# A change to a kernel

A Trainium2 kernel in raw Bass. Each change is traced through the code before it is run; then its result is given, and at the end why.

## The inputs

From the reference program:

~~~python
D_MODEL = 1024
BATCH = 1
SEQ = 1024
DEPTH = 1
HEAD_DIM = 64
ATTN_HEADS = 8
ATTN_W = ATTN_HEADS * HEAD_DIM
CONV_W = 256
MEM_HEADS = 4
MEM_W = MEM_HEADS * HEAD_DIM
MIX_W = ATTN_W + CONV_W + MEM_W
N_MEM = 256
DILATED_PATTERNS = ((128, 1), (512, 4), (2048, 16))
ROPE_THETA = 500000.0
ROT_DIM = HEAD_DIM // 4
CONV_K = 31
FFN_CONV_K = 3
D_FF = 2816
IN_COLS = 3 * ATTN_W + 2 * CONV_W + MEM_W
SPLITS = (ATTN_W, 2 * ATTN_W, 3 * ATTN_W, 3 * ATTN_W + 2 * CONV_W)
NORM_EPS = 1e-6
NEG_INF = -1e30
GRID_W = 64
CTX_LEN = 256
ROPE_THETA_2 = 10000.0
F32 = jnp.float32
A_HEADS = 4
A_QK = HEAD_DIM
A_V = 2 * HEAD_DIM
A_QBLOCK = 128
B_HEADS = 4
B_DK = HEAD_DIM // 2
B_DV = HEAD_DIM
B_GATE_RANK = 16
B_GATE_TAU = 16.0
B_CHUNK = 64
C_HEADS = 4
C_DH = HEAD_DIM
NA_ROWS = 8
NA_COLS = 16
A_WIDTH = A_HEADS * A_V
B_WIDTH = B_HEADS * B_DV
C_WIDTH = C_HEADS * C_DH
MIX_WIDTH = A_WIDTH + B_WIDTH + C_WIDTH
IN_WIDTH = sum(IN_SIZES)
N_GROUPS = 4
EXPERTS_PER_GROUP = 8
TOP_K = 2
def setup_inputs(seed=0):
    out = dict(first_inputs(seed))
    for name, value in second_inputs(seed + 1).items():
        if name != "x":
            out[name + "_2"] = value
    return out
def setup_inputs(seed=0):
    import zlib
    import numpy as np
    out = dict(_drawn_inputs(seed))
    spreads = {}
    factors = {'mix_norm_g': 5.757,
     'mem_norm_g': 8.0,
     'q_norm_g': 8.0,
     'k_norm_g': 8.0,
     'mq_norm_g': 8.0,
     'mk_norm_g': 8.0,
     'conv_dw_b': 4.134,
     'conv_ln_g': 5.199,
     'conv_ln_b': 6.263,
     'ffn_norm_g': 3.53,
     'ffn_dw_b': 3.458,
     'b_mod_2': 2.802,
     'norm1_g_2': 8.0,
     'norm2_g_2': 5.651,
     'diff_lambda_2': 4.728,
     'diff_sub_g_2': 43.133,
     'gla_w_decay_2': 3.892,
     'gla_b_decay_2': 8.0,
     'gla_norm_g_2': 8.0,
     'na_rel_bias_2': 64.0,
     'b_router_group_2': 8.0,
     'b_router_expert_2': 27.761,
     'final_g_2': 8.823}
    for name, (base, spread) in spreads.items():
        noise = np.random.default_rng([zlib.crc32(name.encode()), seed]).standard_normal(out[name].shape)
        drawn = base * np.exp(spread * noise) if base else spread * noise
        out[name] = jnp.asarray(drawn.astype(out[name].dtype))
    for name, factor in factors.items():
        out[name] = (out[name] * factor).astype(out[name].dtype)
    return out
~~~

## The kernel

This version passes the check below. Parts that the changes do not touch are left out, as marked.

~~~python
from contextlib import ExitStack
import numpy as np
import concourse.bass as bass
from concourse import mybir
F32 = mybir.dt.float32
I32 = mybir.dt.int32
U32 = mybir.dt.uint32
U8 = mybir.dt.uint8
ACT = mybir.ActivationFunctionType
ALU = mybir.AluOpType
AX = mybir.AxisListType
P = 128
T = 1024
D = 1024
KD = D // P
NMEM = 256
NCTX = 256
FF = 2816
KF = FF // P
KH = KF // 2
DQ = KH * P
BANK = 512
# ... lines 23 to 35 left out
    def sb(self, name, shape, dt=F32):
        return self.ctx.enter_context(self.nc.sbuf_tensor(f"{self.tag}_{name}", shape, dt))
    def ps(self, name, shape, dt=F32):
        return self.ctx.enter_context(self.nc.psum_tensor(f"{self.tag}_{name}", shape, dt))
    def sem(self, name):
        self.sems.append(self.nc.alloc_semaphore(f"{self.tag}_{name}"))
        return self.sems[-1]
class Steps:
    def __init__(self, eng, sem):
        self.eng, self.sem, self.n, self.i, self.k = eng, sem, 0, None, 0
# ... lines 46 to 65 left out
    def __init__(self, nc, sb, tag, w_dram, K, count, first=0):
        self.dram, self.K, self.count, self.first = w_dram, K, count, first
# ... lines 68 to 82 left out
        for dst, src, sem in self.copies:
            sp.dma_start(dst, src).then_inc(sem, 16)
def attention(nc, tag, cst, pairs, q, keys, v, KT, diff=None, scratch=None, ahead=None):
    out = q
    tiles = T // P
    I = pairs * tiles
# ... lines 89 to 195 left out
                def keep(i, g):
                    t, j = i % tiles, i * ng + g
                    if i % 4 == 0 and i // 4 >= PT and g == 0:
                        act.wait_ge(o_ready, i // 4 - PT + 1)
                    act.wait_ge(t_ready, j + 1)
                    to = groups[g]
                    cuts = [y for y in range(len(to) + 1) if y in (0, len(to)) or to[y][1] != to[y - 1][1] + 1]
                    for a, b in zip(cuts, cuts[1:]):
                        ins = nc.scalar.activation(
                            probT[i // 4 % PT][:, to[a][0], to[a][1]:to[a][1] + b - a, t % 4 * P:(t % 4 + 1) * P],
                            t_banks[j % 2][:, a * P:b * P].rearrange("p (x n) -> p x n", n=P), ACT.Copy)
                    ins.then_inc(t_free, 1)
# ... lines 208 to 229 left out
                def mix(i):
                    a = i % NP
                    if diff is None:
                        dve.wait_ge(p_ready, 2 * i + 2)
                        st.done(V.reciprocal(mixing[:, i, :], den[:, i, :]))
                        V.tensor_tensor(prob[:, a], prob[:, a], mixing[:, i, :].unsqueeze(2).broadcast_to([P, 2, NS]),
                                        ALU.mult).then_inc(d_ready, 1)
                    else:
                        dve.wait_ge(p_ready, 2 * i + 2)
                        st.done(V.reciprocal(mixing[:, i, 0:1], den[:, i, 1:2]))
                        st.done(V.scalar_tensor_tensor(out=mixing[:, i, 1:2], in0=mixing[:, i, 0:1], scalar=diff[0],
                                                       in1=den[:, i, 0:1], op0=ALU.mult, op1=ALU.mult))
                        V.scalar_tensor_tensor(out=prob[:, a, 0, :], in0=prob[:, a, 1, :], scalar=mixing[:, i, 1:2],
                                               in1=prob[:, a, 0, :], op0=ALU.mult, op1=ALU.add).then_inc(d_ready, 1)
# ... lines 244 to 260 left out
    I = pairs * tiles
# ... lines 262 to 366 left out
                def keep(i, u):
                    if i % 4 == 0 and i // 4 >= PT and u == 0:
                        act.wait_ge(o_ready, i // 4 - PT + 1)
                    act.wait_ge(t_ready, 2 * i + u + 1)
                    nc.scalar.activation(probT[:, i // 4 % PT, u, i % 4, :], t_ps[:, u, :], ACT.Copy).then_inc(t_free, 1)
# ... lines 372 to 429 left out
def near_attention(nc, din, cst, q, k, kx, v2, vn, bias, bias_in, scratch, ahead, other, other_den, gain):
    out, v = q, v2[:, :, 512:768]
    pairs, tiles = 2, T // P
    heads, NB_ = 4, bias.shape[1]
    pieces = [(m, x) for m in range(heads) for x in range(2)]
    I = pairs * tiles
# ... lines 436 to 438 left out
    with Phase(nc, "an") as ph:
# ... lines 440 to 447 left out
        rows, eps_sq = ph.sb("rows", [P, heads * TT]), ph.sb("eps_sq", [P, heads * TT])
# ... lines 449 to 451 left out
        vn_in, squared, summed, meaned, rooted, widened, spread_ready, normed = (ph.sem(x) for x in (
            "vn_in", "squared", "summed", "meaned", "rooted", "widened", "spread_ready", "normed"))
        groups = [[(0, x) for x in range(4)], [(1, x) for x in range(4)], [(0, 4), (1, 4)]]
        with nc.Block() as block:
# ... lines 456 to 473 left out
            def _(pe):
                def scores(i):
                    m, t = i // tiles, i % tiles
                    R, C = t // 4, t % 4
# ... lines 478 to 536 left out
                        mm = nc.tensor.transpose(n_ps[:, t * P:(t + 1) * P], sq[:, p, t * P:(t + 1) * P], cst["ident"])
# ... lines 538 to 564 left out
                def keep(i, g):
                    if i % 4 == 0 and i // 4 >= PT and g == 0:
                        act.wait_ge(o_ready, i // 4 - PT + 1)
                    act.wait_ge(t_ready, 3 * i + g + 1)
                    b = i // 4 % PT
                    if g < 2:
                        ins = nc.scalar.activation(probT[:, b, g, i % 4, 0:4 * P], t_ps[:, (3 * i + g) % 2, :], ACT.Copy)
                    else:
                        ins = nc.scalar.activation(probT[:, b, :, i % 4, 4 * P:5 * P],
                                                   t_ps[:, (3 * i + g) % 2, 0:2 * P].rearrange("p (u n) -> p u n", u=2), ACT.Copy)
                    ins.then_inc(t_free, 1)
# ... lines 576 to 628 left out
                def finish(p):
                    m, x = pieces[p]
                    dve.wait_ge(spread_ready, p + 1)
                    half = other[:, m, x * BANK:(x + 1) * BANK]
                    V.scalar_tensor_tensor(out=half, in0=n_ps[:], scalar=gain[:, m:m + 1], in1=half, op0=ALU.mult,
                                           op1=ALU.mult).then_inc(normed, 1)
# ... lines 635 to 660 left out
    pairs = [(4 + 2 * i, 5 + 2 * i) for i in range(5)]
    NP = len(pairs)
    order = [0, 2, 1, 3] + [c for c0, c1 in pairs for c in (c1, c0)]
# ... lines 664 to 671 left out
    half = 15
# ... lines 673 to 689 left out
        diag = spare.rearrange("p (t n) -> p t n", t=TT)
# ... lines 691 to 697 left out
        S = ph.ps("S", [P, T])
# ... lines 699 to 706 left out
        product_done, copied, added, weights_added, tokens_added = (ph.sem(x) for x in (
            "product_done", "copied", "added", "weights_added", "tokens_added"))
# ... lines 709 to 717 left out
        squared, summed, rooted, inverted, heads_ready, step = (ph.sem(s) for s in (
            "squared", "summed", "rooted", "inverted", "heads_ready", "step"))
# ... lines 720 to 1084 left out
                def keep(j):
                    kind, c = tiles[j]
                    dve.wait_ge(tile_done, tile_no(j))
                    if kind == "p":
                        V.tensor_tensor(proj[:, c, :], acc[:, j % 2, :], rstd[:], ALU.mult).then_inc(dve_kept, 1)
                    else:
                        V.tensor_tensor(km[:, c, :], acc[:, j % 2, 0:NMEM], mrstd[:], ALU.mult).then_inc(dve_kept, 1)
# ... lines 1092 to 1163 left out
                    ins = V.tensor_copy(heads[g:g + 8], cst["ident"][g:g + 8, g:g + 8].unsqueeze(2).broadcast_to([8, 8, 64]))
# ... lines 1165 to 1167 left out
                V.tensor_tensor(diag[:], cst["ident"].unsqueeze(1).broadcast_to([P, TT, P]),
                                tok[:].unsqueeze(2).broadcast_to([P, TT, P]), ALU.mult).then_inc(tok_ready, 1)
# ... lines 1170 to 1271 left out
                    V.tensor_tensor(diag[:, 0:2, :], cst["ident"].unsqueeze(1).broadcast_to([P, 2, P]),
                                    mtok[:].unsqueeze(2).broadcast_to([P, 2, P]), ALU.mult).then_inc(mtok_ready, 1)
# ... lines 1274 to 1333 left out
    W = KD * 2 * P
# ... lines 1335 to 1349 left out
        mixed = [hidden[:, 4:8, :], hidden[:, 12:16, :]]
# ... lines 1351 to 1359 left out
        diag = flat[:, 0:T].rearrange("p (t n) -> p t n", t=TT)
# ... lines 1361 to 1370 left out
        done, dve_kept, act_kept, scaled, squared, sum_added, tok_ready, tok_inverted, rstd_ready, step = (ph.sem(s) for s in (
            "done", "dve_kept", "act_kept", "scaled", "squared", "sum_added", "tok_ready", "tok_inverted", "rstd_ready", "step"))
# ... lines 1373 to 1603 left out
                V_.tensor_tensor(diag, cst["ident"].unsqueeze(1).broadcast_to([P, TT, P]),
                                 tok[:].unsqueeze(2).broadcast_to([P, TT, P]), ALU.mult).then_inc(tok_inverted, 1)
# ... lines 1606 to 1666 left out
def down_and_in(nc, din, vecs, cst, h, hidden, V, down_ready, mod, gains, lam_out, pr, pc, v2, vr, h_dram, h_back, ffn_ps):
    tag = "dn"
    a1, ac, a2, shc = gains
    neg_lam, sub_g = lam_out
    TR = TT + 2
    LOW = 7
# ... lines 1673 to 1679 left out
    pairs = [(10, 11), (0, 1), (2, 3), (4, 5), (12, 13), (14, 15), (6, 16)]
    M = len(pairs)
    order = [8, 9] + [c for pair in pairs for c in pair] + [LOW]
    rows = [(0, t) for t in range(TR)] + [(1, t) for t in (TT, TT + 1)] + [(1, t) for t in range(TT)]
    prods = [("h", 8, 1), ("h", 9, 1), ("h", 8, 0), ("h", 9, 0)]
    for m, pair in enumerate(pairs):
# ... lines 1686 to 1690 left out
    NR = 6
# ... lines 1692 to 1696 left out
    with Phase(nc, tag) as ph:
# ... lines 1698 to 1710 left out
        diag = flat[:, 0:T].rearrange("p (t n) -> p t n", t=TT)
# ... lines 1712 to 1727 left out
        down_done, added, turned_b, s14_ready, s2_ready, s3_ready = (ph.sem(s) for s in (
            "down_done", "added", "turned_b", "s14_ready", "s2_ready", "s3_ready"))
# ... lines 1730 to 1734 left out
        swapped = [ph.sem("swapped0"), ph.sem("swapped1")]
        act_kept, c_done, multiplied, summed, squared, sum_added, step = (ph.sem(s) for s in (
            "act_kept", "c_done", "multiplied", "summed", "squared", "sum_added", "step"))
# ... lines 1738 to 1763 left out
        with nc.Block() as block:
# ... lines 1765 to 2005 left out
            def _(act):
# ... lines 2007 to 2037 left out
                for u, (m, a) in enumerate(units):
                    act.wait_ge(multiplied, u + 1)
                    nc.scalar.activation(prod[:, u % 2, :], prod[:, u % 2, :], ACT.Copy,
                                         accum_out=mod[:, m:m + 1, a]).then_inc(summed, 1)
# ... lines 2042 to 2147 left out
                    V_.tensor_tensor(diag[:, 4 * x:4 * x + 4, :], cst["ident"].unsqueeze(1).broadcast_to([P, 4, P]),
                                     t.unsqueeze(2).broadcast_to([P, 4, P]), ALU.mult).then_inc(tok_inverted, 1)
# ... lines 2150 to 2283 left out
                V_.tensor_tensor(cdiag, cst["ident"].unsqueeze(1).broadcast_to([P, 2, P]),
                                 ctok[:].unsqueeze(2).broadcast_to([P, 2, P]), ALU.mult).then_inc(tok_inverted, 1)
# ... lines 2286 to 2298 left out
E_ = 32
BR = 96
GR = BR // 32
NB = 56
NBI = NB + 1
MIN_NB = -(-2 * T // BR)
ROWS = 7
GROUP, GROUPS = 9, 3
TT = T // P
# ... lines 2308 to 2314 left out
def gla_and_out(nc, tag, cst, vecs, din, h, h_dram, gate2, others, w, dec_in, wb, xb, pr, pc, rows, V):
    W = T + NCTX
    C = T // P
# ... lines 2318 to 2321 left out
    out, gate = pr[:, 6:8, :], pr[:, 15:17, :]
    b_dec, gain = vecs["b_dec"], vecs["gla_g"]
    n_out = 2 * KD
    with Phase(nc, tag) as ph:
        z, e, keep_ = (V[:, x * 2 * W:(x + 1) * 2 * W].rearrange("p (a t) -> p a t", a=2) for x in range(3))
        pairs = [V[:, x * 2 * T:(x + 1) * 2 * T].rearrange("p (a t) -> p a t", a=2) for x in range(3)]
# ... lines 2328 to 2333 left out
        S = ph.sb("S", [P, 2, C, 4 * 64])
# ... lines 2335 to 2354 left out
        u_ready, u_used, state_ready, unit_ready, kept_dve, kept_act, o_ready, o_kept = (ph.sem(s) for s in (
            "u_ready", "u_used", "state_ready", "unit_ready", "kept_dve", "kept_act", "o_ready", "o_kept"))
        part_done, part_added = ph.sem("part_done"), ph.sem("part_added")
        squared, summed, rooted, inverted, widened, spread, gated, normed = (ph.sem(s) for s in (
# ... lines 2359 to 2368 left out
        with nc.Block() as block:
# ... lines 2370 to 2455 left out
                        mm = nc.tensor.transpose(ps[:, 2 + j % 2, x * P:(x + 1) * P], src[4 * j + x], cst["ident"])
# ... lines 2457 to 2494 left out
                        mm = nc.tensor.transpose(n_spread[i][:, t * P:(t + 1) * P], wide[:, i, t * P:(t + 1) * P], cst["ident"])
# ... lines 2496 to 2498 left out
            def _(act):
# ... lines 2500 to 2520 left out
                def keep(n, units):
                    m = GLA_HALVES[n - 1]
                    for u in units:
                        act.wait_ge(unit_ready, 4 * n + u + 1)
                        kept_until(act, 4 * n + u - 4)
                        src = ring[u % 2].rearrange("p h (c t) -> p (h c) t", t=P)
                        for r in range(0, P, m):
                            to = r ^ m
                            ins = nc.scalar.activation(at_unit(u // 2, u % 2)[r:r + m, :, to:to + m],
                                                       src[r:r + m, :, to:to + m], ACT.Copy)
                        ins.then_inc(kept_act, 1)
# ... lines 2532 to 2562 left out
            def _(dve):
# ... lines 2564 to 2579 left out
                def arguments(n):
                    m = GLA_HALVES[n - 1]
                    nb = T // (2 * m)
                    half = "p (n h m) -> p n h m"
# ... lines 2584 to 2595 left out
                def keep(n, units):
                    if n in by_act:
                        return
                    mask = cst["ident"] if n == 0 else masks[:, n - 1, :]
                    mask = mask.unsqueeze(1).broadcast_to([P, 8, P])
                    for u in units:
                        dve.wait_ge(unit_ready, 4 * n + u + 1)
                        src = ring[u % 2].rearrange("p h (c t) -> p (h c) t", t=P)
                        dst = at_unit(u // 2, u % 2)
                        if n == 0:
                            ins = V_.scalar_tensor_tensor(out=dst, in0=src, scalar=2.0, in1=mask, op0=ALU.mult, op1=ALU.mult)
                        else:
                            kept_until(dve, 4 * n + u - 4)
                            ins = V_.copy_predicated(dst, mask, src)
                        ins.then_inc(kept_dve, 1)
# ... lines 2611 to 2678 left out
                for i in range(2):
                    dve.wait_ge(squared, i + 1)
                    V_.tensor_tensor(out[:, i, :], out[:, i, :], gate[:, i, :], ALU.mult).then_inc(gated, 1)
                for i in range(2):
                    r_ = n_rows[:, i].rearrange("p t y -> p (t y)")
                    dve.wait_ge(rooted, i + 1)
                    V_.reciprocal(r_, r_).then_inc(inverted, 1)
                    dve.wait_ge(inverted, i + 1)
                    V_.tensor_copy(wide[:, i, :].rearrange("p (t y n) -> p t y n", t=TT, y=2), n_rows[:, i].unsqueeze(
                        3).broadcast_to([P, TT, 2, 64])).then_inc(widened, 1)
# ... lines 2689 to 2695 left out
def route(nc, tag, cst, vecs, din, h, mixed, wb, big, V, mod, a2, r, h2_dram, wu, u_ready, xb, x_ready):
    def m(j):
        return mod[:, j * KD:(j + 1) * KD, 0]
    NR = ROWS
    n = KD
    with Phase(nc, tag) as ph:
        spread = big[:, 0, :].rearrange("p (k n) -> p k n", k=KD)
        sq, ssum = big[:, 2:4, :], big[:, 5, :]
        rows = V[:, 0:NR * T].rearrange("p (x n) -> p x n", x=NR)
# ... lines 2705 to 2713 left out
        lg, pen, le, cand, both, cumx = (carve(TT, x) for x in (36, E_, E_, E_, E_, E_))
# ... lines 2715 to 2719 left out
        std, swapped = r["std"], r["swapped"]
# ... lines 2721 to 2726 left out
        rstd, flag = ph.sb("rstd", [P, TT]), ph.sb("flag", [P, NB])
        which = ph.sb("which", [P, 2 * TT, NB])
        acc = ph.ps("acc", [P, 2, T])
# ... lines 2730 to 2735 stand in the diff
        row_stored = [ph.sem(f"row_stored{u}") for u in range(NR)]
        route_in, final_in, wa_ready, ws_ready, spread_ready, const_ready, row_made, row_kept, ids_kept = (ph.sem(s) for s in (
            "route_in", "final_in", "wa_ready", "ws_ready", "spread_ready", "const_ready", "row_made", "row_kept", "ids_kept"))
        done, half_done, added, squared, sum_added, logits_ready, logits_kept, logits_turned, summed, rooted, rstd_ready = (ph.sem(s) for s in (
            "done", "half_done", "added", "squared", "sum_added", "logits_ready", "logits_kept", "logits_turned", "summed", "rooted", "rstd_ready"))
        turned, evicted, both_ready, pre_ready, first_ready, lanes_ready, ids_ready, exp_in, exp_done, step = (
            ph.sem(s) for s in ("turned", "evicted", "both_ready", "pre_ready", "first_ready", "lanes_ready",
                                "ids_ready", "exp_in", "exp_done", "step"))
# ... lines 2744 to 2747 left out
        with nc.Block() as block:
            @block.sync
            def _(sp):
                sp.dma_start(wr[:], din["w_route"]).then_inc(route_in, 16)
                sp.dma_start(b_row[:], din["b_route"].partition_broadcast(P)).then_inc(route_in, 16)
                sp.dma_start(r["final"], din["final_row"].partition_broadcast(P)).then_inc(final_in, 16)
                for t in range(TT):
                    sp.wait_ge(evicted, t + 1)
                    sp.dma_start(h2_dram[t * P:(t + 1) * P, :], rows[:, t % NR, :]).then_inc(row_stored[t % NR], 16)
                sp.wait_ge(first_ready, 1)
                first = sp.value_load(r["first"][0:1, 0:1], min_val=0, max_val=E_ - 1)
# ... lines 2759 to 2762 left out
                sp.wait_ge(x_ready[0], 16)
# ... lines 2764 to 2769 left out
            def _(pe):
                def logits(k, x):
                    pe.wait_ge(added, k + 1 if k < n - 1 else n + x)
# ... lines 2773 to 2782 left out
                def token_sums(x):
# ... lines 2784 to 2787 left out
                    mm.then_inc(summed, 1)
# ... lines 2789 to 2794 left out
                for j in range(n):
                    if j >= 2:
                        pe.wait_ge(added, j - 1)
# ... lines 2798 to 2829 left out
                        mm = nc.tensor.transpose(acc[:, t % 2, k * P:(k + 1) * P], h[:, k, t * P:(t + 1) * P], cst["ident"])
                    mm.then_inc(turned, 1)
                pe.wait_ge(both_ready, 1)
                nc.tensor.matmul(pre_ps, cst["before"], both.rearrange("p t e -> p (t e)"), start=True, stop=False)
                nc.tensor.matmul(pre_ps, cst["ones"], cumx.rearrange("p t e -> p (t e)"), start=False, stop=True)
                nc.tensor.matmul(tot_ps, cst["ones"], total, start=True, stop=True).then_inc(pre_ready, 1)
                for x in range(2 * TT):
                    pe.wait_ge(lanes_ready, x // TT + 1)
                    mm = nc.tensor.matmul(listed_ps, which[:, x, :], lanes[:, x, 0:BR], start=(x == 0), stop=(x == 2 * TT - 1))
                mm.then_inc(listed_ready, 1)
                pe.wait_ge(evicted, TT)
                pe.wait_ge(block_made, 1)
# ... lines 2842 to 2847 stand in the diff
                    act.wait_ge(added, j + 1)
                    if j >= 3:
                        act.wait_ge(sum_added, j - 1)
                    nc.scalar.activation(ssum if j == 0 else sq[:, j % 2, :], h[:, j, :], ACT.Square).then_inc(squared, 1)
                    if j == 2:
                        act.wait_ge(row_made, 1)
                        row = S.rearrange("p c n -> p (c n)")
                        nc.scalar.activation(r["gate5"][0:BR], row[0:BR, 0:8 * BR], ACT.Copy)
# ... lines 2856 to 2861 left out
                for x in range(2):
                    s = slice(x * BANK, (x + 1) * BANK)
                    act.wait_ge(added, n + x)
                    if x == 0:
                        act.wait_ge(sum_added, n - 2)
                    nc.scalar.activation(sq[:, j % 2, s], h[:, j, s], ACT.Square).then_inc(squared, 1)
                    act.wait_ge(logits_ready, x + 1)
                    nc.scalar.activation(lgT[:, s], S[:, x, :], ACT.Copy).then_inc(logits_kept, 1)
                act.wait_ge(summed, 2)
                nc.scalar.activation(std, tok_ps, ACT.Sqrt, bias=cst["eps"], scale=1.0 / D).then_inc(rooted, 1)
                act.wait_ge(rstd_ready, 1)
                for t in range(TT):
# ... lines 2874 to 2876 left out
                    nc.scalar.activation(rows[:, t % NR, :], acc[:, t % 2, :], ACT.Copy, scale=rstd[:, t:t + 1]).then_inc(
# ... lines 2878 to 2882 left out
            def _(pool):
                nc.gpsimd.memset(xb[0:BR], 0.0).then_inc(x_cleared, 1)
# ... lines 2885 to 2888 left out
                for u in range(2):
                    pool.indirect_dma_start(xb[0:BR, u, :], None, h2_dram,
                                            bass.IndirectOffsetOnAxis(ap=r["ids"][0:BR, u:u + 1], axis=0),
                                            bounds_check=T - 1, oob_is_err=False).then_inc(x_ready[u], 16)
            @block.vector
            def _(dve):
# ... lines 2895 to 2898 left out
                def add_square(k):
                    dve.wait_ge(squared, k + 1)
# ... lines 2901 to 2916 left out
                ident = cst["ident"].unsqueeze(1).broadcast_to([P, KD, P])
                V_.memset(wa[:, :, 36:64], 0.0)
                V_.tensor_tensor(halves[:], cst["ident"][:, 0:36], cst["ident"][:, 64:100], ALU.add)
                V_.tensor_tensor(wa[:, :, 0:36], wr[:], wide(a2, 36), ALU.mult).then_inc(wa_ready, 1)
# ... lines 2921 to 2938 left out
                for x in range(2):
# ... lines 2940 to 2943 left out
                    dve.wait_ge(squared, n + x)
# ... lines 2945 to 2947 left out
                dve.wait_ge(rooted, 1)
                V_.reciprocal(rstd[:], std).then_inc(rstd_ready, 1)
# ... lines 2950 to 2958 left out
                for g in range(4):
                    last = V_.tensor_tensor(le[:, :, g * 8:g * 8 + 8], lg[:, :, 4 + g * 8:12 + g * 8],
# ... lines 2961 to 2983 left out
                V_.tensor_copy(r["first"], one_bex).then_inc(first_ready, 1)
# ... lines 2985 to 2996 left out
                    st.done(V_.tensor_tensor(here, wide(blkf[:, a], NB), cst["block"].unsqueeze(1).broadcast_to([P, TT, NB]),
                                             ALU.is_equal))
# ... lines 2999 to 3007 left out
                st.done(V_.tensor_copy(r["count"], cnt))
# ... lines 3009 to 3012 left out
                V_.tensor_copy(listed[:], listed_ps).then_inc(listed_kept, 1)
                dve.wait_ge(block_turned, 1)
                V_.tensor_copy(r["block"][0:1, :], block_ps).then_inc(block_kept, 1)
                dve.wait_ge(ids_ready, 1)
                st.done(V_.tensor_scalar(flag[0:BR], ids_ps[0:BR], -float(T), -float(T), ALU.is_ge, ALU.mult))
# ... lines 3018 to 3024 stand in the diff
    with Phase(nc, tag) as ph:
# ... lines 3026 to 3033 stand in the diff
        x_ps = ps[:, 0:2, :].rearrange("p a (k n) -> p (a k) n", n=P)
        up_ps, y_ps = ps[:, 2:4, :], ps[:, 4:6, :]
# ... lines 3036 to 3042 stand in the diff
        idx_set, turned, xT_ready, up_done, silu_done, hid_ready, h_turned, hT_ready, y_done, y_kept = (ph.sem(x) for x in (
            "idx_set", "turned", "xT_ready", "up_done", "silu_done", "hid_ready", "h_turned", "hT_ready", "y_done",
            "y_kept"))
        gates_ready, summed, scaled, added, mixed, squared, rooted, inverted, finished, step = (ph.sem(x) for x in (
            "gates_ready", "summed", "scaled", "added", "mixed", "squared", "rooted", "inverted", "finished", "step"))
        def used(eng):
            return eng.value_load(r["count"][0:1, 0:1], min_val=1, max_val=NB)
        def used_pairs(eng):
            return eng.value_load(r["count"][0:1, 1:2], min_val=1, max_val=NB // 2)
        with nc.Block() as block:
            @block.sync
            def _(sp):
# ... lines 3055 to 3075 left out
                                load_down(i, 0, i * 2)
                pairs = used_pairs(sp)
                load_down(pairs - 1, 1, pairs * 2 - 1)
# ... lines 3079 to 3088 stand in the diff
            def _(pool):
                nb = used(pool)
                pool.sem_inc(y_free, 2)
                pool.sem_inc(row_set, 1)
                def gather(i, u, nth):
                    nc.gpsimd.tensor_copy(idx[:, u:u + 1], ids[:, bass.ds(i * 2 + u, 1)]).then_inc(idx_set, 1)
                    pool.wait_ge(idx_set, nth)
                    pool.sem_inc(pool_seen, 1)
                    pool.indirect_dma_start(xb[0:BR, u, :], None, h2_dram,
# ... lines 3098 to 3113 stand in the diff
                gather(1, 1, 2)
                pool.wait_ge(turned, 4)
                gather(2, 0, 3)
                scatter(0, 0)
                with pool.Fori(2, NB // 2) as i:
# ... lines 3119 to 3136 left out
            def _(pe):
# ... lines 3138 to 3146 left out
                def turn(i, u):
                    pe.wait_ge(x_ready[u], i * 16 + 16)
                    pe.wait_ge(xT_ready, i * 2 + (u + 1))
                    for k in range(KD):
                        mm = nc.tensor.transpose(x_ps[:, k, 0:BR], xb[0:BR, u, k * P:(k + 1) * P], cst["ident"][0:BR, 0:BR])
                    mm.then_inc(turned, 1)
                def product(i, u, s, first=False):
# ... lines 3154 to 3156 left out
                    pe.wait_ge(u_ready[2 * s + u], i * 16 + 16)
# ... lines 3158 to 3171 left out
                def down(i, u):
                    pe.wait_ge(hT_ready, i * 2 + (u + 2))
                    pe.wait_ge(d_ready[u], i * 16 + 16)
                    pe.wait_ge(y_kept, i * 2 + (u + 1))
                    for c in range(2):
                        for k in range(KH):
                            def rows(g):
# ... lines 3179 to 3193 stand in the diff
                product(0, 0, 1)
                product(0, 1, 0)
# ... lines 3196 to 3215 left out
                pairs = used_pairs(pe)
                turn_hidden(pairs - 1, 1)
# ... lines 3218 to 3228 stand in the diff
                    act.sem_inc(s, n)
                def keep_x(i, u, first=False):
                    act.wait_ge(turned, i * 2 + (u + 2))
                    act.wait_ge(up_done, i * 2 + (u + 1))
                    for k in range(KD):
                        ins = nc.scalar.activation(xT[:, u, k, :], x_ps[:, k, 0:BR], ACT.Identity, bias=shift[:, k:k + 1],
                                                   scale=a2[:, k:k + 1])
                        if first:
                            ins.then_inc(first_xT, 1)
                    if first:
# ... lines 3239 to 3241 left out
                        ins.then_inc(xT_ready, 1)
                def silu(i, u):
# ... lines 3244 to 3259 stand in the diff
                        with act.Fori(0, GROUP) as j:
                            i = act.snap(o * GROUP + j + 1)
# ... lines 3262 to 3282 stand in the diff
            def _(dve):
                nb = used(dve)
                dve.sem_inc(hid_ready, 1)
                dve.sem_inc(hT_ready, 1)
                dve.sem_inc(y_kept, 1)
                def weigh():
                    st = Steps(dve, step)
                    g4, top, gate, V_ = r["g4"], r["top"], r["gate"], nc.vector
# ... lines 3291 to 3293 left out
                    st.done(V_.reciprocal(gate[:, 0], low[:]))
                    st.done(V_.tensor_tensor(gate[:, 1], gate[:, 0], top, ALU.mult))
                    st.done(V_.tensor_tensor(low[:], gate[:, 1], gate[:, 0], ALU.subtract))
                    st.done(V_.tensor_tensor(low[:], low[:], r["swapped"], ALU.mult))
# ... lines 3298 to 3304 stand in the diff
                    nc.vector.tensor_copy(hT[:], h_ps[:]).then_inc(hT_ready, 1)
                def multiply(i, u):
# ... lines 3307 to 3309 left out
                    nc.vector.tensor_tensor(hid[:, 1, :], hid[:, 0, :], up_ps[:, 1, 0:W], ALU.mult).then_inc(hid_ready, 1)
                def keep_y(i, u):
# ... lines 3312 to 3314 left out
                    nc.vector.tensor_tensor(y[:, u, 0:2 * W].rearrange(by_group, g=GR, c=2),
                                            y_ps[:, :, 0:W].rearrange("p c (g n) -> p g c n", g=GR),
                                            r["gate5"].rearrange(by_group, g=GR, c=2), ALU.mult).then_inc(y_kept, 1)
# ... lines 3318 to 3333 left out
                pairs = used_pairs(dve)
# ... lines 3335 to 3337 left out
                for t in range(PET, TT):
                    dve.wait_ge(scaled, t - PET + 1)
                    row = rows[:, t % ROWS, :]
# ... lines 3341 to 3366 stand in the diff
                return ctx.enter_context(nc.sbuf_tensor(name, shape, dt))
            diff_den = sb("diff_den", [P, 4 * TT, 2])
# ... lines 3369 to 3376 left out
def experts_block(nc, din, cst, vecs, h, h_dram, mod, a2, big, pc, vr, V, w_o2, dec_in, out, stack):
    with ExitStack() as outer:
# ... lines 3379 to 3390 stand in the diff
        u_ready = [nc.alloc_semaphore(f"{half}_ready{u}") for half in ("gate", "up") for u in range(2)]
        x_ready = [nc.alloc_semaphore("x_ready0"), nc.alloc_semaphore("x_ready1")]
        with nc.sbuf_tensor("wb", [P, KD, 2 * P], F32) as wb:
# ... lines 3394 to 3400 stand in the diff
    f = np.float32
    ident = np.eye(P, dtype=f)
# ... lines 3403 to 3405 left out
    def logs(count):
        return -np.where(count > 0, np.log(np.maximum(count, 1)), NEG).astype(f)
# ... lines 3408 to 3424 left out
    small = {"ones": np.ones((P, P), f), "ident": ident, "window64": window64, "window128": window128,
# ... lines 3426 to 3431 left out
def program(nc, din, out, upto=99):
    small, tables = constants()
    with ExitStack() as ctx:
        def sb(name, shape, dt=F32):
            return ctx.enter_context(nc.sbuf_tensor(name, shape, dt))
# ... lines 3437 to 3453 left out
        a1, ac, a2, shc = (sb(x, [P, KD]) for x in ("a1", "ac", "a2", "shc"))
        with ExitStack() as stack:
            def inner(name, shape, dt=F32):
                return stack.enter_context(nc.sbuf_tensor(name, shape, dt))
            big = inner("big", [P, KF, T])
# ... lines 3459 to 3498 left out
def lay_out(x):
# ... lines 3500 to 3506 left out
    small, tables = constants()
# ... lines 3508 to 3528 left out
def more(x, d, v, tables, col, wtiles, wrows):
# ... lines 3530 to 3546 left out
    d["gla_masks"] = np.stack([((i // (2 * m_) == j // (2 * m_)) & (i // m_ != j // m_)).astype(np.uint8) for m_ in GLA_HALVES],
                              axis=1)
# ... lines 3549 to 3561 left out
    def by_half(w, halves):
        e, rows, width = w.shape
        return np.ascontiguousarray(w.reshape(e, rows // P, P, halves, width // halves).transpose(0, 3, 2, 1, 4)).reshape(
            e, halves, P, -1)
    order = [c * BANK + g * P + i for g in range(GR) for c in range(2) for i in range(P)]
# ... lines 3567 to 3593 left out
~~~

## The check

Each version is built for the chip and then run in the instruction-level simulator with its race detector on. The run must end, and the outputs must be finite and agree with the reference within bounds. A version can fail by a data race, a semaphore race, a deadlock, NaN or inf, wrong values, a read of memory that it has not written, or a refusal by the build. The simulator fills memory that was never written with NaN and refuses most reads of bytes that still belong to an earlier tile.

## Change 1, to the kernel above

~~~diff
--- before.py
+++ after.py
@@ -2730,6 +2730,7 @@
         S = ph.ps("S", [P, 2, BANK])
         Q = ph.ps("Q", [P, BANK])
         const_ps, tot_ps, ids_ps, tok_ps, pre_ps = Q[:, 0:36], Q[:, 64:96], Q[:, 128:128 + NB], Q[:, 200:208], Q[:, 256:512]
+        third_ps = Q[:, 256:256 + 2 * 64].rearrange("p (g n) -> p g n", g=2)
         lt_ps = S[:, 0, 0:TT * 36].rearrange("p (t e) -> p t e", t=TT)
         lgT = ph.sb("lgT", [P, T])
         listed_ps, listed = S[0:NB, 1, 0:BR], ph.sb("listed", [NB, BR])
@@ -2842,6 +2843,9 @@
                 nc.tensor.matmul(block_ps, bex[0:NB], cst["ident"][0:NB, 0:NB], start=True, stop=True).then_inc(block_turned, 1)
                 pe.wait_ge(listed_kept, 1)
                 nc.tensor.transpose(ids_ps[0:BR], listed[:], cst["ident"][0:NB, 0:NB]).then_inc(ids_ready, 1)
+                for g in range(1, GR):
+                    mm = nc.tensor.transpose(third_ps[0:32, g - 1, 0:NB], listed[:, 32 * g:32 * g + 32], cst["ident"][0:NB, 0:NB])
+                mm.then_inc(ids_ready, 1)
             @block.scalar
             def _(act):
                 for j in range(n - 1):
@@ -3018,7 +3022,9 @@
                 V_.scalar_tensor_tensor(out=r["ids"][0:BR, 0:NB], in0=ids_ps[0:BR], scalar=2.0 * T, in1=flag[0:BR], op0=ALU.add,
                                         op1=ALU.add).then_inc(ids_kept, 1)
                 V_.tensor_scalar(r["rows"][0:BR, :], ids_ps[0:BR], 2.0 * T, None, ALU.add)
-def experts(nc, tag, cst, din, r, ids, h2_dram, y_dram, wu, u_ready, xb, x_ready, f0, f1, y, hid, a2, shift, h, rows, out):
+                dve.wait_ge(ids_ready, 2)
+                V_.tensor_scalar(r["thirds"][0:32], third_ps[0:32, :, 0:NB], 2.0 * T, None, ALU.add)
+def experts(nc, tag, cst, din, r, ids, h2_dram, tables, wu, u_ready, xb, x_ready, f0, f1, y, hid, a2, shift, h, rows, out):
     H = 512
     KH = H // P
     PET = 4
@@ -3026,8 +3032,11 @@
         ph.sems += u_ready + x_ready
         wd = ph.sb("wd", [P, 2, KH, D])
         xT = ph.sb("xT", [P, 2, KD, BR])
-        idx, row_at = ph.sb("idx", [P, 2], I32), ph.sb("row_at", [P, 2], I32)
+        idx, row_at, third_at = ph.sb("idx", [P, 2], I32), ph.sb("row_at", [P, 2], I32), ph.sb("third_at", [P, 2, 2, 1], I32)
         W = 4 * BR
+        SCATTERS = 1 + GR
+        y_wide, y_rest = tables
+        order = [t for pair in zip(range(PET), range(PET, TT)) for t in pair]
         hT = ph.sb("hT", [P, GR, P])
         ss, rms, low, pg = (ph.sb(x, [P, TT]) for x in ("ss", "rms", "low", "pg"))
         ps = ph.ps("ps", [P, 8, BANK])
@@ -3036,7 +3045,7 @@
         h_ps = ps[:, 6, 0:GR * P].rearrange("p (k n) -> p k n", n=P)
         sum_ps = [ps[:, 2 * c:2 * c + 2, :] for c in (0, 1, 3, 2)]
         d_ready = [ph.sem("d_ready0"), ph.sem("d_ready1")]
-        moved, stored = [ph.sem("moved0"), ph.sem("moved1")], [ph.sem("stored0"), ph.sem("stored1")]
+        stored = [ph.sem("stored0"), ph.sem("stored1")]
         got0, got1 = ([ph.sem(f"got{a}_{t}") for t in range(TT)] for a in range(2))
         pool_seen, row_set, y_free, out_stored = (ph.sem(x) for x in ("pool_seen", "row_set", "y_free", "out_stored"))
         gate_done, first_xT = ph.sem("gate_done"), ph.sem("first_xT")
@@ -3079,10 +3088,12 @@
                 for f, got, a in ((f0, got0, 0), (f1, got1, 1)):
                     sp.wait_ge(up_done, pairs * 2 + (a + 1))
                     sp.wait_ge(y_free, pairs * 2 + (a + 1))
-                    for t in (4, 0, 5, 1, 6, 2, 7, 3) if a == 0 else range(TT):
-                        sp.dma_start(f[:, t, :], y_dram[a * T + t * P:a * T + (t + 1) * P, :]).then_inc(got[t], 16)
-                for t in range(TT):
-                    sp.wait_ge(finished, t + 1)
+                    for t in order:
+                        tile = slice(a * T + t * P, a * T + (t + 1) * P)
+                        sp.dma_start(f[:, t, 0:2 * W], y_wide[tile, :]).then_inc(got[t], 16)
+                        sp.dma_start(f[:, t, 2 * W:D], y_rest[tile, :]).then_inc(got[t], 16)
+                for n, t in enumerate(order):
+                    sp.wait_ge(finished, n + 1)
                     sp.dma_start(out[t * P:(t + 1) * P, :], f1[:, t, :]).then_inc(out_stored, 16)
                 sp.wait_ge(out_stored, 16 * TT)
             @block.gpsimd
@@ -3098,16 +3109,21 @@
                                             bass.IndirectOffsetOnAxis(ap=idx[0:BR, u:u + 1], axis=0),
                                             bounds_check=T - 1, oob_is_err=False).then_inc(x_ready[u], 16)
                 def free(i, u):
-                    pool.wait_ge(stored[u], i * 16 + 16)
+                    pool.wait_ge(stored[u], i * (16 * SCATTERS) + 16 * SCATTERS)
                     pool.sem_inc(y_free, 1)
                 def scatter(i, u):
                     nc.gpsimd.tensor_copy(row_at[0:BR, u:u + 1], r["rows"][0:BR, bass.ds(i * 2 + u, 1)]).then_inc(row_set, 1)
-                    pool.wait_ge(row_set, i * 2 + (u + 2))
+                    nc.gpsimd.tensor_copy(third_at[0:32, u], r["thirds"][0:32, :, bass.ds(i * 2 + u, 1)]).then_inc(row_set, 1)
+                    pool.wait_ge(row_set, i * 4 + (2 * u + 3))
                     pool.sem_inc(pool_seen, 1)
-                    pool.wait_ge(moved[u], i * (16 * GR) + 16 * GR)
+                    pool.wait_ge(y_kept, i * 2 + (u + 2))
                     pool.sem_inc(pool_seen, 1)
-                    pool.indirect_dma_start(y_dram, bass.IndirectOffsetOnAxis(ap=row_at[0:BR, u:u + 1], axis=0), y[0:BR, u, :], None,
+                    pool.indirect_dma_start(y_wide, bass.IndirectOffsetOnAxis(ap=row_at[0:BR, u:u + 1], axis=0), y[0:BR, u, :], None,
                                             bounds_check=2 * T - 1, oob_is_err=False).then_inc(stored[u], 16)
+                    for g in range(GR):
+                        at = third_at[0:32, u, g - 1, :] if g else row_at[0:32, u:u + 1]
+                        pool.indirect_dma_start(y_rest, bass.IndirectOffsetOnAxis(ap=at, axis=0), y[BR:P, u, g * 2 * P:(g + 1) * 2 * P], None,
+                                                bounds_check=2 * T - 1, oob_is_err=False).then_inc(stored[u], 16)
                 pool.wait_ge(turned, 2)
                 gather(1, 0, 1)
                 pool.wait_ge(turned, 3)
@@ -3179,15 +3195,17 @@
                                 return hT[:, k, 32 * g:32 * g + 32] if k < GR else hT[:, g, BR:P]
                             mm = grouped(y_ps[:, c, :], rows, wd[:, u, k, c * BANK:(c + 1) * BANK], k == 0, k == KH - 1)
                     mm.then_inc(y_done, 1)
-                def token_sum(t):
+                def residual(t):
                     for k in range(KD):
                         nc.tensor.matmul(sum_ps[t][:, k // 4, k % 4 * P:(k % 4 + 1) * P], h[:, k, t * P:(t + 1) * P], cst["ident"],
                                          start=(k % 4 == 0), stop=False)
-                    pe.wait_ge(got0[t], 16)
+                def weighted(t, a, f, got):
+                    pe.wait_ge(got[t], 32)
                     for half in range(2):
-                        mm = nc.tensor.matmul(sum_ps[t][:, half, :], r["diag"][:, t, :], f0[:, t, half * BANK:(half + 1) * BANK],
-                                              start=False, stop=True)
-                    mm.then_inc(summed, 1)
+                        mm = nc.tensor.matmul(sum_ps[t][:, half, :], r["diag1"][t] if a else r["diag"][:, t, :],
+                                              f[:, t, half * BANK:(half + 1) * BANK], start=False, stop=(a == 1))
+                    if a:
+                        mm.then_inc(summed, 1)
                 turn(0, 0)
                 product(0, 0, 0, True)
                 turn(0, 1)
@@ -3218,11 +3236,13 @@
                 down(pairs - 1, 1)
                 pe.wait_ge(gates_ready, 1)
                 pe.wait_ge(xT_ready, pairs * 2 + 2)
-                token_sum(0)
-                token_sum(1)
-                token_sum(2)
-                pe.wait_ge(y_kept, pairs * 2 + 1)
-                token_sum(3)
+                for t in range(PET):
+                    if t == PET - 1:
+                        pe.wait_ge(y_kept, pairs * 2 + 1)
+                    residual(t)
+                    weighted(t, 0, f0, got0)
+                for t in range(PET):
+                    weighted(t, 1, f1, got1)
             @block.scalar
             def _(act):
                 for s, n in ((xT_ready, 1), (silu_done, 1)):
@@ -3244,16 +3264,11 @@
                     act.wait_ge(gate_done, i * 2 + (u + 1))
                     act.wait_ge(hid_ready, i * 2 + (u + 1))
                     nc.scalar.activation(hid[:, 0, :], up_ps[:, 0, 0:W], ACT.Silu).then_inc(silu_done, 1)
-                def move_y(i, u):
-                    act.wait_ge(y_kept, i * 2 + (u + 2))
-                    for g in range(GR):
-                        act.dma_start(y[32 * g:32 * g + 32, u, 2 * W:D], y[BR:P, u, g * 2 * P:(g + 1) * 2 * P]).then_inc(moved[u], 16)
                 keep_x(0, 0, True)
                 silu(0, 0)
                 keep_x(0, 1)
                 silu(0, 1)
                 keep_x(1, 0)
-                move_y(0, 0)
                 nb = used(act)
                 with act.Fori(0, GROUPS) as o:
                     with act.If(o * (2 * GROUP) + 2 < nb):
@@ -3262,21 +3277,22 @@
                             with act.If(i * 2 < nb):
                                 silu(i, 0)
                                 keep_x(i, 1)
-                                move_y(i - 1, 1)
                                 silu(i, 1)
                                 keep_x(i + 1, 0)
-                                move_y(i, 0)
-                pairs = used_pairs(act)
-                move_y(pairs - 1, 1)
                 act.wait_ge(gates_ready, 1)
                 for t in range(PET, TT):
-                    act.wait_ge(got0[t], 16)
+                    act.wait_ge(got0[t], 32)
                     nc.scalar.activation(f0[:, t, :], f0[:, t, :], ACT.Copy, scale=r["gate"][:, 0, t:t + 1]).then_inc(scaled, 1)
                 nc.scalar.activation(rms[:, 0:1], cst["eps"], ACT.Sqrt)
-                for t in range(TT):
-                    act.wait_ge(mixed, t + 1)
-                    nc.scalar.activation(f0[:, t, :], f1[:, t, :], ACT.Square, accum_out=ss[:, t:t + 1]).then_inc(squared, 1)
-                    act.wait_ge(squared, t + 1)
+                for n, t in enumerate(order):
+                    if t < PET:
+                        act.wait_ge(summed, t + 1)
+                        x = sum_ps[t].rearrange("p a n -> p (a n)")
+                    else:
+                        act.wait_ge(mixed, t - PET + 1)
+                        x = f1[:, t, :]
+                    nc.scalar.activation(f0[:, t, :], x, ACT.Square, accum_out=ss[:, t:t + 1]).then_inc(squared, 1)
+                    act.wait_ge(squared, n + 1)
                     nc.scalar.activation(rms[:, t:t + 1], ss[:, t:t + 1], ACT.Sqrt, bias=cst["eps"],
                                          scale=1.0 / D).then_inc(rooted, 1)
             @block.vector
@@ -3298,7 +3314,10 @@
                     st.done(V_.tensor_tensor(gate[:, 0], gate[:, 0], low[:], ALU.add))
                     st.done(V_.tensor_tensor(gate[:, 1], gate[:, 1], low[:], ALU.subtract))
                     V_.tensor_tensor(r["diag"], cst["ident"].unsqueeze(1).broadcast_to([P, PET, P]),
-                                     gate[:, 0, 0:PET].unsqueeze(2).broadcast_to([P, PET, P]), ALU.mult).then_inc(gates_ready, 1)
+                                     gate[:, 0, 0:PET].unsqueeze(2).broadcast_to([P, PET, P]), ALU.mult)
+                    for t in range(PET):
+                        ins = V_.tensor_scalar(r["diag1"][t], cst["ident"], gate[:, 1, t:t + 1], None, ALU.mult)
+                    ins.then_inc(gates_ready, 1)
                 def keep_hidden(i, u):
                     dve.wait_ge(h_turned, i * 2 + (u + 2))
                     dve.wait_ge(y_done, i * 2 + (u + 2))
@@ -3341,26 +3360,21 @@
                     nc.vector.scalar_tensor_tensor(out=row, in0=row, scalar=r["std"][:, t:t + 1], in1=f0[:, t, :], op0=ALU.mult,
                                                    op1=ALU.add).then_inc(added, 1)
                 def mix(t):
+                    dve.wait_ge(added, t - PET + 1)
+                    dve.wait_ge(got1[t], 32)
+                    nc.vector.scalar_tensor_tensor(out=f1[:, t, :], in0=f1[:, t, :], scalar=r["gate"][:, 1, t:t + 1], in1=rows[:, t % ROWS, :],
+                                                   op0=ALU.mult, op1=ALU.add).then_inc(mixed, 1)
+                def finish(n, t):
+                    dve.wait_ge(rooted, n + 1)
+                    nc.vector.reciprocal(rms[:, t:t + 1], rms[:, t:t + 1]).then_inc(inverted, 1)
+                    dve.wait_ge(inverted, n + 1)
+                    x = sum_ps[t].rearrange("p a n -> p (a n)") if t < PET else f1[:, t, :]
+                    nc.vector.scalar_tensor_tensor(out=f1[:, t, :], in0=x, scalar=rms[:, t:t + 1],
+                                                   in1=r["final"], op0=ALU.mult, op1=ALU.mult).then_inc(finished, 1)
+                for n, t in enumerate(order):
                     if t < PET:
-                        dve.wait_ge(summed, t + 1)
-                        rest = sum_ps[t].rearrange("p a n -> p (a n)")
-                    else:
-                        dve.wait_ge(added, t - PET + 1)
-                        rest = rows[:, t % ROWS, :]
-                    dve.wait_ge(got1[t], 16)
-                    nc.vector.scalar_tensor_tensor(out=f1[:, t, :], in0=f1[:, t, :], scalar=r["gate"][:, 1, t:t + 1], in1=rest,
-                                                   op0=ALU.mult, op1=ALU.add).then_inc(mixed, 1)
-                def finish(t):
-                    dve.wait_ge(rooted, t + 1)
-                    nc.vector.reciprocal(rms[:, t:t + 1], rms[:, t:t + 1]).then_inc(inverted, 1)
-                    dve.wait_ge(inverted, t + 1)
-                    nc.vector.scalar_tensor_tensor(out=f1[:, t, :], in0=f1[:, t, :], scalar=rms[:, t:t + 1],
-                                                   in1=r["final"], op0=ALU.mult, op1=ALU.mult).then_inc(finished, 1)
-                mix(0)
-                for t in range(TT):
-                    if t + 1 < TT:
-                        mix(t + 1)
-                    finish(t)
+                        mix(t + PET)
+                    finish(n, t)
 def second_block(nc, din, cst, vecs, h, mod, neg_lam, sub_g, pr, pc, v2, vr, o2_first):
     with ExitStack() as ctx:
             def sb(name, shape, dt=F32):
@@ -3379,12 +3393,14 @@
         def keep(name, shape, dt=F32):
             return outer.enter_context(nc.sbuf_tensor(name, shape, dt))
         h2_dram = nc.dram_tensor("h2_dram", (T, D), F32).ap()
-        y_dram = nc.dram_tensor("y_dram", (2 * T, D), F32).ap()
-        blk, ids, out_rows = keep("blk", [P, NB], I32), keep("ids", [P, NBI], I32), keep("out_rows", [P, NB], I32)
+        y_wide, y_rest = (nc.dram_tensor(x, (2 * T, n), F32).ap() for x, n in (("y_wide", 8 * BR), ("y_rest", D - 8 * BR)))
+        blk, ids = keep("blk", [P, NB], I32), keep("ids", [P, NBI], I32)
         count, first_expert = keep("count", [P, 3], I32), keep("first_expert", [P, 1], I32)
-        small = big[:, 20, 4 * P:4 * P + 9 * TT]
+        small = big[:, 20, 4 * P:8 * P]
         r = {"g4": small[:, 0:4 * TT].rearrange("p (t g) -> p t g", t=TT), "top": small[:, 4 * TT:5 * TT],
-             "gate": small[:, 5 * TT:7 * TT].rearrange("p (a t) -> p a t", a=2), "std": small[:, 7 * TT:8 * TT], "swapped": small[:, 8 * TT:9 * TT], "rows": out_rows[:], "block": blk[:], "count": count[:], "ids": ids[:], "first": first_expert[:],
+             "gate": small[:, 5 * TT:7 * TT].rearrange("p (a t) -> p a t", a=2), "std": small[:, 7 * TT:8 * TT], "swapped": small[:, 8 * TT:9 * TT],
+             "rows": small[:, 9 * TT:9 * TT + NB], "thirds": small[:, 9 * TT + NB:9 * TT + 3 * NB].rearrange("p (g n) -> p g n", g=2),
+             "diag1": [big[:, (18, 21)[t // 2], 8 * BR + t % 2 * P:8 * BR + (t % 2 + 1) * P] for t in range(4)], "block": blk[:], "count": count[:], "ids": ids[:], "first": first_expert[:],
              "gate5": big[:, 18, 0:8 * BR], "final": big[:, 19, :], "diag": big[:, 20, 0:4 * P].rearrange("p (t n) -> p t n", n=P)}
         wu = big[:, 0:16, :].rearrange("p a n -> p (a n)").rearrange("p (u s k n) -> p u s k n", u=2, s=2, k=KD)
         xb = keep("xb", [P, 2, D])
@@ -3394,7 +3410,7 @@
             gla_and_out(nc, "go", cst, vecs, din, h, h_dram, mod[:, 2 * KD:3 * KD, 0], cols(big[:, 8:14, :]), w_o2, dec_in, wb[:], xb,
                         big[:, 0:17, :], pc, vr, V)
             route(nc, "ro", cst, vecs, din, h, cols(big[:, 6:8, :]), wb, big, V, mod, a2, r, h2_dram, wu, u_ready, xb, x_ready)
-        experts(nc, "ex", cst, din, r, ids[:], h2_dram, y_dram, wu, u_ready, xb, x_ready, big[:, 0:8, :], big[:, 8:16, :], big[:, 16:18, :],
+        experts(nc, "ex", cst, din, r, ids[:], h2_dram, (y_wide, y_rest), wu, u_ready, xb, x_ready, big[:, 0:8, :], big[:, 8:16, :], big[:, 16:18, 0:8 * BR],
                 big[:, 21, 0:8 * BR].rearrange("p (a n) -> p a n", a=2), a2, mod[:, 3 * KD:4 * KD, 0], h,
                 V[:, 0:ROWS * T].rearrange("p (x n) -> p x n", n=T), out)
 def constants():
~~~

### Trace

1. The diff, in order:
- Route names `third_ps = Q[:, 256:384]`, inside `pre_ps` (Q 256:512). Q is one 2 KiB bank.
- PE adds two transposes of `listed` into `third_ps[0:32]`, and `ids_ready` now reaches 2.
- DVE adds a wait at 2 and writes `r["thirds"]`.
- Experts takes two DRAM tables, adds `third_at`, and drops `moved`.
- SP issues two loads per tile and stores in `order`.
- Pool makes one wide and three narrow scatters. `stored` rises 64 per block and `row_set` rises 2.
- PE splits `token_sum` into `residual` and `weighted`, with f1 added through `diag1`.
- ACT loses `move_y` and squares from PSUM or f1.
- DVE builds `diag1` and reorders `mix` and `finish`.
- `rows`, `thirds` and `diag1` move into `big`, and `y` narrows to 768 columns.

2. Does `third_ps` overwrite `pre_ps` while it is in use? The new transposes follow `pe.wait_ge(listed_kept, 1)`. DVE raises that with the copy of `listed_ps`, whose matmuls waited on `lanes_ready`. The lanes descend from the prefix sums, and the DVE consumer lines are partly left out, but that dependency places the `pre_ps` reads earlier. The columns are free.

3. Are the new reads of `listed` legal? `listed` is [56, 96]. For g=1 columns 32:64 give an output [32, 56], and g=2 gives 64:96. Both fit `third_ps[0:32, g-1, 0:56]` and are fp32. The bytes were written by the copy behind `listed_kept`.

4. Who touches bank Q around `ids_ready`? PE issues `transpose(ids_ps[0:BR], ...).then_inc(ids_ready, 1)`, then at once two transposes into `third_ps[0:32]`, with no wait between. DVE issues `dve.wait_ge(ids_ready, 1)`, then reads `ids_ps[0:BR]` for `flag`, again for `r["ids"]`, again for `r["rows"]`. Only after those does it wait for 2.
- The addresses are disjoint: ids is columns 128:184, thirds starts at 256.
- The bank is the same (Q is [P, 512] fp32, 2048 bytes), and partitions 0:32 lie in both accesses.

5. Does anything order the second and third transposes against the first DVE read? At semaphore value 1 both engines may proceed: DVE reads Q quadrant 0 while PE writes Q quadrant 0. PE does not wait for `ids_kept` before these transposes, and DVE does not wait for 2 before its first three reads. The Trainium skill's PSUM page says two engines on one bank and one 32-partition quadrant collide even at disjoint columns, and asks for semaphores by bank. This pair is open.

6. Does the older code show the same pattern around it? PE waits `evicted` at TT before the `block_ps` matmul, which fits a home in `acc`; its declaration is left out. DVE may read `block_ps` while PE transposes to Q, so those would be different banks. Later, PE holds residual t=3 until `y_kept`, since `sum_ps[3]` is banks 4:6, the same as `y_ps`. Banks are kept apart there; the new pair departs from that.

7. Pool counts. `row_set` starts at 1. scatter(0,0) makes 3 and waits 0+3. scatter(0,1) makes 5 and waits 5. scatter(1,0) makes 7 and waits 4+3. Each wait covers every raise made so far. `stored[u]` gains 4×16=64 per block: free(0,u) waits 64, free(1,u) 128, free(27,u) 1792. Each is a full total, so no partial DMA count can satisfy it.

8. Does the scatter see y? `keep_y(i,u)` brings `y_kept` from 1 to 2i+u+2, exactly what Pool waits for. Widths: y[0:96, u, 0:768] goes to `y_wide` [2048, 768]. y[96:128, u, 256g:256g+256] goes to `y_rest` [2048, 256] at 32 indices: `row_at[0:32]` for g=0, and `third_at[0:32,u,g-1,:]`, shape [32,1], otherwise. Those partitions hold the rest of rows 32g to 32g+31, as the removed move did. Removing the ACT move takes no other wait away.

9. Index values. `r["rows"]` is now fp32 within `small`. Integers up to 4096 are exact, and `tensor_copy` casts into I32 `row_at`. Offsets: rows at 72:128, thirds at 128:240, inside 512. `diag1` sits in rows 18 and 21 at 768:1024, beside `gate5` and `hid`, which end at 768. No overlap.

10. Loads. Each tile gets 16+16 on `got[t]`, and all readers wait 32. Columns 0:768 and 768:1024 fill the row. SP's `y_free` wait is `pairs * 2 + (a + 1)`, unchanged and one raise per block still.

11. Tail on PE. `residual` starts each bank at k%4==0, and the other three writes cover fresh columns. `weighted(t,0)` and `weighted(t,1)` accumulate, and `summed` follows the last. Banks for t=0..3 are 0:2, 2:4, 6:8, 4:6, disjoint, so ACT squaring tile 0 is clear of PE finishing tile 1. `diag1` is written before `gates_ready`, its increment being on the last tensor_scalar in the DVE queue; `gate[:, 1]` is finished by `st.done`.

12. Tail order is [0,4,1,5,2,6,3,7]. DVE n=0 mixes 4, and finish(0,0) waits `rooted` 1, which ACT gives after `summed` 1. n=1 t=4: ACT waits `mixed` 1, already raised. n=2 mixes 5 and t=1 needs `summed` 2. n=6 mixes 7, t=3 needs `summed` 4. n=7 needs `mixed` 4. No cycle. ACT overwrites f0[t] only after `summed` or `mixed`, both past its readers. DVE overwrites f1[t] only after `rooted`. SP stores after `finished` n+1.

13. Weighing. Counts, shapes, values and the tail close. The one place left open is bank Q: two PE transposes after the increment that releases three DVE reads of the same bank and quadrant. It is unordered on every schedule, though whether the accesses overlap depends on timing and on the detector judging by bank rather than bytes. The forecast is a PSUM bank conflict in route, with a pass the main alternative.

Verdict before the run: it fails with a data race (chance of passing: 30 in 100).

### Result

The version failed with a data race.

~~~text
PsumBankConflict: PSUM bank conflict (core 0): DVE READ(ro_Q) and the earlier PE WRITE(ro_Q) both use PSUM bank 6, partitions 0-31, and nothing orders them: the earlier instruction is PE instruction #4726 and engine DVE is only synchronized with PE instructions through #4724.
Prior Instruction I-12674 :  PE Matmult out=[dt.float32@ro_Q_set+320:[[512, 32], [1, 56]]] in=[dt.float32@pack_set+128:[[661, 56], [1, 56]], dt.float32@ro_listed_set+64:[[96, 56], [1, 32]]] start_tensor_calc=True stop_tensor_calc=True is_transpose=True tile_size=(64, 32) tile_position=(0, 0)  update:S[ro_ids_ready]++1
Current Instruction I-12975 : DVE TensorScalarPtr wait:S[ro_ids_ready]>=1 out=[dt.float32@ro_flag_set:[[56, 96], [1, 56]]] in=[dt.float32@ro_Q_set+128:[[512, 96], [1, 56]], -1024, -1024] op0=AluOpType.is_ge reverse0=False op1=AluOpType.mult reverse1=False apply_transpose=False is_tensor_scalar_addr=False is_scalar_tensor_tensor=False is_tensor_tensor_scan=False negate_second_output=False  update:S[ro_step]++1
~~~

## Trying a fix

Step 5 found it. PE #4726 is the last `third_ps` transpose, writing `ro_Q` partitions 0-31; DVE's `flag` read waits only for `ro_ids_ready` 1, so it is synchronized through #4724, the `ids_ps` transpose. The first read needs count 2, which also covers the `ids` and `rows` reads.

~~~diff
--- before.py
+++ after.py
@@ -3018,10 +3018,9 @@
                 dve.wait_ge(block_turned, 1)
                 V_.tensor_copy(r["block"][0:1, :], block_ps).then_inc(block_kept, 1)
-                dve.wait_ge(ids_ready, 1)
+                dve.wait_ge(ids_ready, 2)
                 st.done(V_.tensor_scalar(flag[0:BR], ids_ps[0:BR], -float(T), -float(T), ALU.is_ge, ALU.mult))
                 V_.scalar_tensor_tensor(out=r["ids"][0:BR, 0:NB], in0=ids_ps[0:BR], scalar=2.0 * T, in1=flag[0:BR], op0=ALU.add,
                                         op1=ALU.add).then_inc(ids_kept, 1)
                 V_.tensor_scalar(r["rows"][0:BR, :], ids_ps[0:BR], 2.0 * T, None, ALU.add)
-                dve.wait_ge(ids_ready, 2)
                 V_.tensor_scalar(r["thirds"][0:32], third_ps[0:32, :, 0:NB], 2.0 * T, None, ALU.add)
 def experts(nc, tag, cst, din, r, ids, h2_dram, tables, wu, u_ready, xb, x_ready, f0, f1, y, hid, a2, shift, h, rows, out):
~~~

PE raises `ids_ready` to 2 only with the last of its three transposes and waits for nothing from DVE between them, so all four DVE reads of Q follow all PE writes there and no cycle arises. No count or allocation changes. The remaining risk is a second fault behind the first: the reuse of `big` for `rows`, `thirds` and `diag1`, which touches left-out lines, or the reordered tail. The printed counts close, so a pass is likely. Chance of passing: 80 in 100.

The patched version passed the check.

The pass confirms that waiting for 2 before the `flag` read orders PE's third-part writes ahead of every DVE read of `ids_ps`; the patched version was not run on a chip. This cures the fault and keeps the change. It gives up any overlap of those transposes with the three `ids_ps` reads. The increment on the `ids_ps` transpose could instead be dropped, with DVE waiting for 1. That form was not tested.

## Why change 1 failed

The deciding rule is on the Trainium skill's PSUM page: accesses of two engines must be kept apart with semaphores by bank and 32-partition quadrant, not by address.

Before the change the `ids_ps` transpose was the last PE instruction there, so no PE write to `Q` followed the increment that released DVE.

A chip is exposed too: the same page gives `PSUM_COLLISION` and wrong reads at disjoint columns on trn2 when the accesses overlap in time. This pair was not run on one.

The trace in hindsight. Steps 4 and 5 decided it, with the right pair, bank and quadrant. The message settles step 13's doubt: the checker judges by bank and partitions, not bytes.

Step 8 is false where it says "Removing the ACT move takes no other wait away". The block also held ACT's own `act.wait_ge(y_kept, i * 2 + (u + 2))`. Pool now carries that wait and ACT does not.

Step 12 is false where it says "DVE overwrites f1[t] only after `rooted`". For t of 4 to 7, `mix` writes `f1[:, t, :]` after `added` and `got1`, before `rooted`. Its sentence "ACT overwrites f0[t] only after `summed` or `mixed`" is false too: for t of 4 to 7, ACT scales `f0[:, t, :]` in place after `gates_ready` and `got0`, before `mixed`. The patched version keeps these lines and passed.

Step 2 leaned partly on left-out consumer lines, and step 6 guessed the bank of `block_ps`.

To carry over. When a change adds PSUM accesses by one engine after an increment that already releases another engine, check whether the two engines' accesses share a PSUM bank and a 32-partition quadrant, even at disjoint columns, and if they do, whether a semaphore orders them.
